# A change to a kernel

A Trainium2 kernel in raw Bass. Each change is traced through the code before it is run; then its result is given, and at the end why.

## The inputs

From the reference program:

~~~python
D_MODEL = 1024
BATCH = 1
SEQ = 256
DEPTH = 1
D_MIX = 2 * D_MODEL
ML_HEADS = 4
ML_DV = D_MODEL // ML_HEADS
ML_DQK = ML_DV // 2
ML_QK = ML_HEADS * ML_DQK
ML_WIDTH = ML_HEADS * ML_DV
SSM_WIDTH = D_MIX - ML_WIDTH
SSM_HEADDIM = 64
SSM_HEADS = SSM_WIDTH // SSM_HEADDIM
SSM_GROUPS = 4
SSM_STATE = 128
SSM_CONV_DIM = SSM_WIDTH + 2 * SSM_GROUPS * SSM_STATE
CONV_K = 5
CHUNK = 128
N_EXPERTS = 64
TOP_K = 8
N_EXPERT_GROUPS = 8
TOPK_GROUPS = 4
D_EXPERT = D_MODEL // 4
ROUTED_SCALE = 2.5
MOE_BLOCK = 512
LN_EPS = 1e-5
RMS_EPS = 1e-5
ALPHA = (2 * DEPTH) ** 0.25
BETA = (8 * DEPTH) ** -0.25
IN_SIZES = (ML_QK, ML_QK, ML_WIDTH, ML_WIDTH, 2 * ML_HEADS, 2 * ML_HEADS, SSM_WIDTH, SSM_CONV_DIM, 2 * SSM_HEADS)
IN_SCALES = (D_MODEL ** -0.5,) * 8 + (0.1 * D_MODEL ** -0.5,)
IN_SPLITS = tuple(int(s) for s in np.cumsum(IN_SIZES)[:-1])
D_IN_PROJ = sum(IN_SIZES)
kernel_name = 'hymba_mlstm_mamba2_moe_encoder_block'
~~~

The reference program's inputs, by name, type and shape:

~~~text
x: float32 [1, 256, 1024]
w_in: float32 [1, 1024, 6192]
ml_i_bias: float32 [1, 8]
ml_f_bias: float32 [1, 8]
ml_norm_w: float32 [1, 1024]
conv_w: float32 [1, 5, 2048]
conv_b: float32 [1, 2048]
dt_bias: float32 [1, 32]
a_log: float32 [1, 32]
d_skip: float32 [1, 16]
ssm_norm_w: float32 [1, 1024]
w_out: float32 [1, 2048, 1024]
ln1_g: float32 [1, 1024]
ln1_b: float32 [1, 1024]
w_router: float32 [1, 1024, 64]
router_bias: float32 [1, 64]
w_exp_gate: float32 [1, 64, 1024, 256]
w_exp_up: float32 [1, 64, 1024, 256]
w_exp_down: float32 [1, 64, 256, 1024]
w_sh_gate: float32 [1, 1024, 256]
w_sh_up: float32 [1, 1024, 256]
w_sh_down: float32 [1, 256, 1024]
ln2_g: float32 [1, 1024]
ln2_b: float32 [1, 1024]
~~~

## The kernel

This version passes the check below. Parts that the changes do not touch are left out, as marked.

~~~python
from contextlib import ExitStack
import concourse.bass as bass
from concourse import mybir
F32 = mybir.dt.float32
F32R = mybir.dt.float32r
BF16 = mybir.dt.bfloat16
I32 = mybir.dt.int32
ALU = mybir.AluOpType
ACT = mybir.ActivationFunctionType
AX_X = mybir.AxisListType.X
P = 128
D = 1024
S = 256
T = S // P
# ... lines 15 to 25 left out
E = 64
# ... lines 27 to 29 left out
FE = D // 4
# ... lines 31 to 33 left out
R = P // 2
# ... lines 35 to 47 left out
O_ST = O_QK + 8 * KIB
# ... lines 49 to 63 left out
UNIT = 8 * KIB
# ... lines 65 to 73 left out
STATIC = 8
STATIC_B = STATIC // 2
STATIC_AT = (0, 1, 3, 4)
BETWEEN = 2
# ... lines 78 to 82 left out
PARTS = 3
PLACES = 22
# ... lines 85 to 93 left out
def build(nc, a, out):
    ctx = ExitStack()
    with ctx:
# ... lines 97 to 100 left out
        arena = ctx.enter_context(nc.sbuf_tensor("arena", [P, O_END], F32))
        arena_at = nc.sbuf_base - 4 * O_END
        def rounded(name, off, *dims):
            assert arena_at % 32 == 0
            return nc.alloc_sbuf_tensor_at(name, [P, *dims], F32R, offset=arena_at + 4 * off)
        def at(off, *dims, rows=P):
# ... lines 107 to 112 left out
            elif len(dims) == 3:
# ... lines 114 to 116 left out
        bank = [ctx.enter_context(nc.psum_tensor(f"bank{i}", [P, 512], F32)) for i in range(8)]
        xT = at(O_XT, KD, S)
        unit = [at(O_RING + i * UNIT, UNIT) for i in range(RING_U)]
        PLACE_AT = [*[O_RING + i * UNIT for i in range(12)], *[O_W + i * UNIT for i in range(9)]]
        place = [*[at(o, UNIT) for o in PLACE_AT], apart[:, :]]
        assert len(place) == PLACES and UNIT == KD * 256 == 2 * D
        assert PLACE_AT[15:21] == [O_OH, O_Z, O_XS, O_HML, O_NRM, O_MORE] and PLACE_AT[9] == O_XT and PLACE_AT[11] + UNIT <= O_XBC
# ... lines 124 to 149 left out
        col_d = at(O_ROWS, S, rows=R)
        col_o = at(O_ROWS + S, S, rows=R)
        row_t = at(O_ROWS + 2 * S, S, rows=R)
        tmp = [at(O_W + i * S, S, rows=R) for i in range(16)]
        g_z, g_nz, g_u, g_w, g_r, g_s, g_s2, g_p, g_sp, g_dec, g_cum, g_x, g_it, g_m, g_tr, g_zero = tmp
        wgi = at(O_HML, KD, 2 * R)
# ... lines 156 to 175 left out
        y_hi = rounded("y_hi", O_ST, D)
        y_lo = rounded("y_lo", O_ST + D, D)
# ... lines 178 to 197 left out
        phhT = at(o_mo + 2 * P + 2 * FE, 2, P)
        hc = [at(O_V + i * KD * P, KD, P) for i in range(2)]
        job_part = packed("job_part", O_ROWS, T, NJ, 3)
        first_part = packed("first_part", O_ROWS + 432, T, STATIC, 3)
        first_rest = at(O_ROWS + 432 + 3 * STATIC, T, STATIC)
        assert 3 * T * NJ // 2 <= 432 and (3 + T) * STATIC <= 80
# ... lines 204 to 210 left out
        rc = small("rc", [R, RC])
# ... lines 212 to 214 left out
        gate_cols = small("gate_cols", [R, 4])
# ... lines 216 to 225 left out
        before = small("before", [P, P], BF16)
# ... lines 227 to 244 left out
        full = [sem(f"full{i}") for i in range(PLACES)]
        free = [sem(f"free{i}") for i in range(PLACES)]
# ... lines 247 to 251 left out
        tokT_read = sem("tokT_read")
# ... lines 253 to 256 left out
        table_ready = sem("table_ready")
        gate_table = sem("gate_table")
# ... lines 259 to 311 left out
        gather_ready = sem("gather_ready")
        gathered = sem("gathered")
        slotT_ready = sem("slotT_ready")
        slotT_read = sem("slotT_read")
# ... lines 316 to 319 left out
        hidT_read = sem("hidT_read")
        down_ready = sem("down_ready")
# ... lines 322 to 325 left out
        yhi_ready = sem("yhi_ready")
        ylo_ready = sem("ylo_ready")
# ... lines 328 to 331 left out
        STORES = ((slice(0, D),), (slice(0, 512), slice(512, D)))
        ML_BANK = [bank[i] for i in (6, 7, 4, 5)]
        GU = slice(0, KD * 512)
        DOWN = slice(KD * 512, KD * 512 + 2 * D)
# ... lines 336 to 340 left out
        assert MIXED[1][1] == OUNITS
# ... lines 342 to 348 left out
        assert W0 + 8 * 6 <= NJ
# ... lines 350 to 359 left out
        assert len(BATCHES) == FIRST_B and len(TURN) == TURN_B
        def static_at(b, turn):
            return turn is None and b in STATIC_AT
        def shared(b, turn):
            return b - SHARED_B if turn is None and SHARED_B <= b < SHARED_B + T else None
        def routed(b, turn):
            if turn is not None:
                return turn * TURN_B + (FIRST_B - T + b)
            return b - min(max(b - SHARED_B, 0), T)
# ... lines 369 to 378 left out
        def width(b, turn):
            if turn is None and b < FIRST_B:
                return BATCHES[b][1]
            return TURN[(b if turn is not None else b - FIRST_B) % TURN_B][1]
        def loads_of(b, turn):
            w = width(b, turn)
            if shared(b, turn):
                return []
            if closes(b, turn) or (turn is None and b < PAIRED_FROM):
                return [[(part, q)] for part in range(PARTS) for q in range(w)]
            if turn is not None or b < WHOLE_FROM:
                return [[(0, q), (1, q)] for q in range(w)] + [[(2, q)] for q in range(w)]
            return [[(part, q) for part in range(PARTS)] for q in range(w)]
        spot, order = {}, {}
        fills, signals = [0] * PLACES, [0] * PLACES
        c = 0
        def take(turn, b, whole):
            nonlocal c
            for i, third in enumerate(whole):
                at_c = c % PLACES
                if i == 0 or at_c == len(PLACE_AT) or PLACE_AT[at_c] != PLACE_AT[at_c - 1] + UNIT:
                    first = at_c
                    signals[first] += 1
                    order[turn is None, b].append([])
                order[turn is None, b][-1].append(third)
                spot[(turn is None, b) + third] = (at_c, fills[at_c], first, signals[first])
                fills[at_c] += 1
# ... lines 406 to 419 stand in the diff
        before_turns = [fills[:], signals[:]]
        for b in range(TURN_B):
            order[False, b] = []
            for whole in loads_of(b, 0):
                take(0, b, whole)
        for part in range(PARTS):
            spot[True, SHARED_B + 1, part, 0] = spot[True, SHARED_B, part, 0]
        turn_fills, turn_signals = [[n - m for n, m in zip(x, y)] for x, y in zip((fills, signals), before_turns)]
        def home(b, turn, part, q):
            return spot[turn is None, b, part, q][0]
        def uses(b, turn, part, q):
            i, n, _, _ = spot[turn is None, b, part, q]
            return n if turn is None else turn * turn_fills[i] + n
        def signal(b, turn, part, q):
            return full[spot[turn is None, b, part, q][2]]
        def landed(b, turn, part, q):
            _, _, i, n = spot[turn is None, b, part, q]
            return n * 16 if turn is None else (turn * turn_signals[i] + n) * 16
        LN2_AT, RESULT = c % PLACES, (c + 1) % PLACES
        ln2 = place[LN2_AT].rearrange("p (i n) -> p i n", i=2)
        ytmp = place[RESULT].rearrange("p (t n) -> p t n", t=T)
        assert all(home(TURN_B - 1, 0, part, q) not in (LN2_AT, RESULT) for part in range(PARTS) for q in range(LAST))
        block = ctx.enter_context(nc.Block())
        @block.sync
        def _(sp):
            for i in range(FIRST):
                k = slice(i * KD // FIRST, (i + 1) * KD // FIRST)
# ... lines 447 to 449 left out
            for u in range(1, UNITS):
# ... lines 451 to 458 left out
                    src = a["wc"][u]
                elif u < ZUNIT:
                    src = a["wn"][u - CUNITS]
                elif u < CUNITS + RUNITS:
                    src = a["wc"][CUNITS + u - ZUNIT]
                else:
                    c = (u - CUNITS - RUNITS) * UNIT
                    src = a["wo"][:, c:c + UNIT]
                sp.dma_start(unit[u % RING_U], src).then_inc(unit_full[u % RING_U], 16)
            number = [sp.alloc_register(f"number{q}") for q in range(4)]
            def third(e, part):
# ... lines 470 to 477 stand in the diff
                sp.dma_start(place[i], third(2 * s + q, part)).then_inc(signal(b, None, part, q), 16)
            def load_batch(b, turn):
                w = width(b, turn)
                jobs = {}
                for whole in order[turn is None, b]:
                    (part, q), n = whole[0], len(whole)
                    if closes(b, turn) and part > 0:
                        break
                    for p, _ in whole[::-1]:
                        if turn is not None or uses(b, turn, p, q):
                            sp.wait_ge(free[home(b, turn, p, q)], uses(b, turn, p, q))
                    src = a["ws"]
                    if shared(b, turn) is None:
# ... lines 491 to 495 left out
                    i = home(b, turn, part, q)
                    sp.dma_start(place[i] if n == 1 else at(PLACE_AT[i], n * UNIT),
                                 src[:, part * UNIT:(part + n) * UNIT]).then_inc(signal(b, turn, part, q), 16)
                if not closes(b, turn):
                    return
                for part in (1, 2):
                    for half in range(2):
                        c = slice(half * D, (half + 1) * D)
                        for q in range(w):
                            i = home(b, turn, part, q)
                            dst, src = place[i][:, c], third(jobs[q], part)[:, c]
                            if half == 0:
                                sp.wait_ge(free[i], uses(b, turn, part, q))
                                sp.dma_start(dst, src).then_inc(last_up if part == 1 else last_down, 16)
                            elif part == 1:
                                sp.dma_start(dst, src).then_inc(full[i], 16)
                for piece in range(2):
                    c = slice(D + piece * 512, D + (piece + 1) * 512)
                    for q in range(w):
# ... lines 515 to 521 stand in the diff
            load_first(8)
            sp.wait_ge(ssm_ready, 3)
            load_first(14)
            sp.wait_ge(ssm_ready, 4)
            load_first(13)
            sp.wait_ge(decay_exp, FAMS * NB)
            load_first(15)
            sp.wait_ge(y_ready, 1)
            load_first(16)
            load_first(19)
            for u in range(4):
                sp.wait_ge(mix_used, u + 1)
                load_first(u)
            load_first(12)
            sp.wait_ge(y_ssm, G)
            load_first(17)
            sp.wait_ge(mix_used, 5)
            load_first(4)
            sp.wait_ge(mix_used, OUNITS)
            for u in range(5, RING_U):
                load_first(u)
            sp.wait_ge(h_ready, 2 * T)
            load_first(10)
            sp.wait_ge(logit_ready, T)
            load_first(9)
            sp.wait_ge(misc_ready, M_H + 4)
# ... lines 548 to 557 stand in the diff
            with sp.Fori(0, n_turns) as j:
                for b in range(TURN_B):
                    load_batch(b, j)
            sp.wait_ge(free[LN2_AT], n_turns * turn_fills[LN2_AT] + before_turns[0][LN2_AT])
            sp.dma_start(place[LN2_AT], a["ln"][:, 2 * D:4 * D].to_broadcast([P, 2 * D])).then_inc(s_ln2, 16)
            for t in range(T):
                for i, c in enumerate(STORES[t]):
                    sp.wait_ge(out_ready[t], i + 1)
                    sp.dma_start(out[0, t * P:(t + 1) * P, c], ytmp[:, t, c]).then_inc(s_out, 16)
            sp.wait_ge(s_out, 16 * sum(len(c) for c in STORES))
        @block.gpsimd
        def _(pool):
# ... lines 570 to 618 left out
            halves = [slice(0, 512), slice(512, D)]
            for half in range(2):
                c = halves[half]
                pool.wait_ge(h_part0, 1 + half)
                nc.gpsimd.tensor_tensor(h_rest[:, c], h[:, 0, c], h_part[0][:, 0, c], ALU.subtract).then_inc(h_rest0, 1)
            for half in range(2):
                c = halves[half]
                pool.wait_ge(h_part1, 1 + half)
                nc.gpsimd.tensor_tensor(h_part[2][:, 0, c], h_rest[:, c], h_part[1][:, 0, c], ALU.subtract
# ... lines 628 to 635 left out
            def gate_split(parts, rest, src):
                pool_link(nc.gpsimd.tensor_copy(parts[:, :, :, 0], src))
                pool_link(nc.gpsimd.tensor_tensor(rest, src, parts[:, :, :, 0], ALU.subtract))
                pool_link(nc.gpsimd.tensor_copy(parts[:, :, :, 1], rest))
                nc.gpsimd.tensor_tensor(parts[:, :, :, 2], rest, parts[:, :, :, 1], ALU.subtract
# ... lines 641 to 646 left out
            gate_split(first_part, first_rest, gate[:, :, 0:STATIC])
            pool.wait_ge(gate_table, 1)
            gate_split(job_part, gateJ, gateJ)
        @block.tensor
        def _(pe):
            def bank_free(n):
                if n == 2:
                    pe.wait_ge(gate_read, 1)
                elif n > 2:
# ... lines 656 to 690 left out
            for n in range(CPAIR + 4, CPAIR + 8):
                project_unit(n)
                if n == CPAIR + 4:
                    pe.wait_ge(s_ident, 16)
                    pe.wait_ge(em_ready, 1)
                    ps = misc(M_COL)
                    for i, src in enumerate((g_tr, g_sp)):
                        for t in range(T):
                            mm = nc.tensor.transpose(ps[:, (2 * i + t) * R:(2 * i + t + 1) * R],
                                                     src[:, t * P:(t + 1) * P], ident[0:R, 0:R])
                    mm.then_inc(misc_ready, 1)
                    ps = misc(M_COL2)
                    for i, src in enumerate((col_d, col_o)):
                        for t in range(T):
                            mm = nc.tensor.transpose(ps[:, (2 * i + t) * R:(2 * i + t + 1) * R],
                                                     src[:, t * P:(t + 1) * P], ident[0:R, 0:R])
                    mm.then_inc(misc_ready, 1)
            pe.wait_ge(proj_evac, 4)
            for hd in range(H):
                ps = misc(M_ST + hd)
                for s in range(T):
                    mm = nc.tensor.matmul(ps[:, s * S:(s + 1) * S], kT[:, hd, s * P:(s + 1) * P], qT[:, hd, :],
# ... lines 713 to 719 left out
            for g in range(G):
                ps = misc(M_CB + g)
                for s in range(T):
                    mm = nc.tensor.matmul(ps[:, s * S:(s + 1) * S], xbc[:, g, s * P:(s + 1) * P],
# ... lines 724 to 726 left out
            for m in range(4):
                ps = misc(M_XS + m)
                t, half = m // 2, m % 2
                for j in range(4):
                    mm = nc.tensor.transpose(ps[:, j * P:(j + 1) * P],
# ... lines 732 to 754 left out
            for g in range(G):
# ... lines 756 to 766 left out
                for c in range(2):
                    ps = bank[6 + g % 2][:, c * S:(c + 1) * S]
                    for d, s, first, last in ((0, 0, True, False), (0, 1, False, False),
                                              (1, 0, False, False), (1, 1, False, True)):
                        for i in range(2):
                            j = 2 * c + i
                            rows_i = slice(i * HP, (i + 1) * HP)
                            if d == s:
                                to = ps[rows_i, :].rearrange("p (u t) -> p u t", u=T)
                                mv_w = both[d][:, :, j, :]
                            else:
                                to = ps[rows_i, s * P:(s + 1) * P]
                                mv_w = wf[2 if d == 0 else 3][:, j, :]
                            col = (4 * g + j) * HP
                            mm = nc.tensor.matmul(to, xdt[:, d, s, col:col + HP], mv_w, start=first, stop=last,
                                                  skip_group_check=True)
                mm.then_inc(ssm_ready, 1)
            def y_transpose(m):
                if m == 0:
                    pe.wait_ge(y_ready, 1)
                ps = misc(M_Y + m)
                for c in range(2):
                    for t in range(T):
                        col = (2 * m + c) * P
                        mm = nc.tensor.transpose(ps[:, (2 * c + t) * P:(2 * c + t + 1) * P],
# ... lines 792 to 812 left out
            for k in range(SPLIT_K):
# ... lines 814 to 817 left out
                if k == SQUARES_AFTER:
                    pe.wait_ge(consts_ready, 1)
                    pe.wait_ge(sq_sum, G)
                    for m in range(2):
                        ps = misc(M_SQ + m)
                        for i in range(2):
                            mm = nc.tensor.matmul(ps[:, i * S:(i + 1) * S], ones, zT[:, 4 * m + 2 * i, :],
# ... lines 825 to 830 left out
            def transposes(t):
                for half in range(2):
                    pe.wait_ge(h_ready, 2 * t + half + 1)
                    ps = misc(M_H + 2 * t + half)
                    for c in range(4):
                        mm = nc.tensor.transpose(ps[:, c * P:(c + 1) * P],
# ... lines 837 to 858 left out
            def ranks(t):
                pe.wait_ge(sel_bf, t + 1)
                to = bank[7][:, 0:E] if t == 0 else bank[3][:, 0:E]
                for i in range(t + 1):
                    mm = nc.tensor.matmul(to, (before if i == t else onesb)[:], selb[:, i, :],
# ... lines 864 to 875 left out
            for half in range(2):
                c = slice(half * 512, (half + 1) * 512)
# ... lines 878 to 884 left out
            for half in range(2):
                c = slice(half * 512, (half + 1) * 512)
# ... lines 887 to 909 left out
            def token_gates():
                pe.wait_ge(gates_done, T)
                pe.wait_ge(tokT_read, 1)
# ... lines 913 to 920 left out
            def job_tables():
                pe.wait_ge(perm_ready, 1)
                pe.wait_ge(tokT_read, 1)
# ... lines 924 to 930 left out
            def gate_tables():
                pe.wait_ge(tokT_read, 2)
                pe.wait_ge(chosen_ready, 1)
                for t in range(T):
                    mm = nc.tensor.matmul(bank[5][:, t * NJ:(t + 1) * NJ], gateT[:, t * P:(t + 1) * P], chosen,
                                          start=True, stop=True)
                mm.then_inc(rank_table, 1)
# ... lines 938 to 950 left out
                                              start=(i == 0), stop=(i == 2))
                mm.then_inc(gather_ready, 1)
            def scatter(t, v, halves=(0, 1), first=False):
                for part in (y_hi, y_lo):
                    for half in halves:
                        mm = nc.tensor.matmul(bank[4 + 2 * t + half][:, :], onehotT[v][:, t, :],
                                              part[:, half * 512:(half + 1) * 512],
                                              start=(first and part is y_hi), stop=False, skip_group_check=True)
                return mm
            pe.wait_ge(h_part2, 2 * T)
            pe.wait_ge(onehot_ready, 1)
# ... lines 962 to 972 stand in the diff
                m = P // w
                at_q = [[home(b, turn, part, q) for q in range(w)] for part in range(PARTS)]
                rows = [slice(q * m, (q + 1) * m) for q in range(w)]
                def gather_next():
                    t_next = shared(b + 1, turn)
# ... lines 978 to 985 stand in the diff
                        if half == 1 and not first:
                            pe.wait_ge(ylo_ready, n * 2 - 1)
                        if t_next is None:
# ... lines 989 to 996 stand in the diff
                    if k == 4 and closes(b, turn):
                        pe.wait_ge(last_up, (turn + 1) * (16 * LAST))
                    elif c == 0 or (k == 6 and closes(b, turn)):
                        for q in range(w):
                            pe.wait_ge(signal(b, turn, part, q), landed(b, turn, part, q))
                    if c == 0:
                        if first:
                            pe.wait_ge(gathered, part + 1)
                    if first and k == TABLES_K - 1:
                        token_tables()
                    if first and k == TABLES_K:
                        job_tables()
                        token_gates()
                    for q in range(w):
                        mm = nc.tensor.matmul(bank[0][rows[q], :], hc[v][:, k, rows[q]],
                                              place[at_q[part][q]][:, c:c + 512],
                                              start=(k == 0), stop=(k == KD - 1))
# ... lines 1014 to 1021 stand in the diff
                        c = column(b, turn)
                        early = static_at(b, turn)
                        table = first_part if early else job_part
                        pe.wait_ge(gate_parts, 1 if early else 2)
                        cols = slice(c, c + w) if turn is None else bass.ds(c, w)
                        for t in range(T):
                            tr = nc.tensor.matmul(bank[1][:, S:S + 3 * w].rearrange("p (q i) -> p q i", i=3),
                                                  onehotb[v][:, t, :], table[:, t, cols, :], start=(t == 0), stop=(t == T - 1))
# ... lines 1030 to 1047 stand in the diff
                    pe.wait_ge(gathered, p * 2 + 3)
                pe.wait_ge(hidden_ready, p + 1)
# ... lines 1050 to 1057 stand in the diff
                    pe.wait_ge(last_down, (turn + 1) * (16 * LAST))
# ... lines 1059 to 1071 stand in the diff
                            to, by = down_columns(ps, at_q[2][q], f, c, n)
                            mm = nc.tensor.matmul(to[rows[q]], phhT[:, f, rows[q]], by, start=(f == 0), stop=(f == 1))
                            if last and f == 1:
                                mm.then_inc(free[at_q[2][q]], 1)
                    return mm
                if t_all is not None:
                    for half in range(2):
                        for f in range(2):
                            to, by = down_columns(bank[4 + 2 * t_all + half], at_q[2][0], f, half * 512, 512)
                            mm = nc.tensor.matmul(to, phhT[:, f, :], by, start=False, stop=False,
                                                  skip_group_check=True)
                    if t_all != 0:
# ... lines 1084 to 1091 stand in the diff
                    pe.wait_ge(last_piece, (turn + 1) * (16 * LAST))
                    down(bank[0], 512, 256).then_inc(down_piece, 1)
                if flushes(b, turn):
                    pe.wait_ge(ylo_ready, n * 2 + 1)
                    for t in range(T):
                        scatter(t, v, (0,)).then_inc(moe_first, 1)
                if closes(b, turn):
                    for q in range(w):
                        pe.wait_ge(signal(b, turn, 2, q), landed(b, turn, 2, q))
                    down(bank[3], 768, 256, last=True)
                    pe.wait_ge(ylo_piece, turn + 1)
            for b in range(FIRST_B):
# ... lines 1104 to 1108 left out
            for piece in range(2):
                if piece:
                    pe.wait_ge(ylo_ready, n_turns * (2 * TURN_B) + 2 * (FIRST_B - T))
                c = slice(piece * 256, (piece + 1) * 256)
                for t in range(T):
                    nc.tensor.matmul(bank[5 + 2 * t][:, c], onehotT[LAST_V][:, t, :], y_hi[:, 512:][:, c],
                                     start=False, stop=False, skip_group_check=True)
                    mm = nc.tensor.matmul(bank[5 + 2 * t][:, c], onehotT[LAST_V][:, t, :], y_lo[:, 512:][:, c],
# ... lines 1117 to 1120 left out
        def _(act):
            for i in range(FIRST):
                k = slice(i * KD // FIRST, (i + 1) * KD // FIRST)
# ... lines 1124 to 1138 left out
            def decay_exps(fam, first=0, end=NB):
                for b, (d, s, t, diag) in list(enumerate(BLOCKS))[first:end]:
# ... lines 1141 to 1146 left out
                    for j in range(4):
                        ps = bank[2 + n % 2][:, j * P:(j + 1) * P]
# ... lines 1149 to 1152 left out
                        ex = nc.scalar.activation(ps, row, ACT.Exp,
# ... lines 1154 to 1220 left out
            H1 = [slice(0, 512), slice(512, D)]
# ... lines 1222 to 1227 left out
            roots(slice(0, 1), 2)
# ... lines 1229 to 1233 left out
            roots(slice(1, 2), 3)
# ... lines 1235 to 1244 left out
            def gather_copy(n, v, half):
                act.wait_ge(gather_ready, n)
                nc.scalar.activation(hc[v][:, 4 * half:4 * half + 4, :],
                                     bank[1 + half][:, :].rearrange("p (k c) -> p k c", k=4), ACT.Copy
                                     ).then_inc(gathered, 1)
            gather_copy(1, 0, 0)
            gather_copy(2, 0, 1)
            act.wait_ge(tokT_ready, 1)
            nc.scalar.activation(rkT[0:E, :], bank[3][0:E, 0:S], ACT.Copy).then_inc(tokT_read, 1)
            act.wait_ge(tokT_ready, 2)
            nc.scalar.activation(gateT, bank[3][0:E, S:2 * S], ACT.Copy).then_inc(tokT_read, 1)
            def expert_batch(b, turn, v):
                p = b if turn is None else turn * TURN_B + (FIRST_B + b)
# ... lines 1258 to 1264 stand in the diff
                    act.wait_ge(sh_gu, 1)
                else:
                    act.wait_ge(free[home(b, turn, 1, q)], uses(b, turn, 1, q) + 1)
# ... lines 1268 to 1281 stand in the diff
                    act.wait_ge(down_piece, turn + 1)
                    nc.scalar.activation(y_hi[:, 512:768], bank[0][:, 0:256], ACT.Copy).then_inc(yhi_piece, 1)
                act.wait_ge(free[home(b, turn, 2, q)], uses(b, turn, 2, q) + 1)
                if closes(b, turn):
                    nc.scalar.activation(y_hi[:, 768:D], bank[3][:, 0:256], ACT.Copy).then_inc(yhi_ready, 1)
                else:
                    nc.scalar.activation(y_hi[:, 512:D], bank[3][:, :], ACT.Copy).then_inc(yhi_ready, 1)
            for b in range(FIRST_B):
                expert_batch(b, None, b % 2)
            n_turns = act.value_load(rounds[0:1, 0:1], min_val=1, max_val=6)
            with act.Fori(0, n_turns) as j:
                for b in range(TURN_B):
                    expert_batch(b, j, (FIRST_B + b) % 2)
            roots(slice(0, T), 4)
        @block.vector
        def _(dve):
# ... lines 1298 to 1305 left out
            link(V.tensor_scalar(g_z, bank[0][0:R, 0:S], rc[:, 0:1], rc[:, 1:2], ALU.add, ALU.mult))
            V.tensor_copy(g_it, bank[0][R:2 * R, 0:S]).then_inc(gate_read, 1)
# ... lines 1308 to 1329 left out
            link(V.scalar_tensor_tensor(out=col_d, in0=g_it, scalar=rc[:, 7:8], in1=g_x, op0=ALU.add,
                                        op1=ALU.subtract))
            link(V.tensor_scalar(col_o, col_d, g0m[:], None, ALU.add))
            link(V.tensor_tensor_scan(g_m[0:RD, :], col_d[0:RD, :], col_d[0:RD, :], NEG, ALU.max, ALU.max))
            link(V.tensor_tensor_scan(g_m[RD:R, ::-1], col_d[RD:R, ::-1], col_d[RD:R, ::-1], NEG, ALU.max,
# ... lines 1335 to 1339 left out
            V.tensor_tensor(g_m, row_t, g_x, ALU.subtract).then_inc(em_arg, 1)
# ... lines 1341 to 1358 left out
            def weights(fam, between=()):
                if fam == 2:
                    dve.wait_ge(ml_ready, 16)
                elif fam > 2:
                    dve.wait_ge(ssm_ready, fam - 2)
                for b, (d, s, t, _) in enumerate(BLOCKS):
# ... lines 1365 to 1372 left out
                    if b < len(between):
                        other, c = between[b]
# ... lines 1375 to 1379 left out
            cols = bank[4][:, 0:4 * R].rearrange("p (i t d r) -> p i t d r", i=2, t=T, d=2)
# ... lines 1381 to 1383 left out
            cols = bank[5][:, 0:4 * R].rearrange("p (i d r) -> p i d r", i=2 * T, d=2)
# ... lines 1385 to 1407 left out
            for t in range(T):
                for hd in range(H):
                    for d in range(2):
                        ps = ML_BANK[n % 4]
                        dst = hml[:, t, hd * DV:(hd + 1) * DV]
                        dve.wait_ge(ml_ready, n + 1)
                        link(V.tensor_scalar(dcol[:, 0:1], ps[:, DV:DV + 1], em_col[:, t, d, hd:hd + 1], None, ALU.max))
                        link(V.scalar_tensor_tensor(out=dcol[:, 0:1], in0=ps[:, DV:DV + 1], scalar=-1.0,
                                                    in1=dcol[:, 0:1], op0=ALU.mult, op1=ALU.max))
                        link(V.reciprocal(dcol[:, 1:2], dcol[:, 0:1]))
                        if d == 0:
                            ins = V.tensor_scalar(dst, ps[:, 0:DV], dcol[:, 1:2], None, ALU.mult)
                        else:
                            ins = V.scalar_tensor_tensor(out=dst, in0=ps[:, 0:DV], scalar=dcol[:, 1:2], in1=dst,
# ... lines 1422 to 1460 left out
            rsqrt(slice(0, 8), 1)
# ... lines 1462 to 1504 left out
            def layer_norm():
                for t in range(T):
                    for half in range(2):
                        dve.wait_ge(mix_used, MIXED[t][half])
                        c = slice(half * 512, (half + 1) * 512)
# ... lines 1510 to 1515 left out
                    link(V.scalar_tensor_tensor(out=h[:, t, :], in0=h[:, t, :], scalar=mv[:, t, 0:1], in1=ln1[:, 0, :],
                                                op0=ALU.subtract, op1=ALU.mult))
                    rsqrt_of(t, 2 + t)
                    for half in range(2):
                        c = slice(half * 512, (half + 1) * 512)
# ... lines 1521 to 1582 left out
            V.tensor_scalar(n_narrow, every, wide, None, ALU.subtract)
# ... lines 1584 to 1589 left out
            V.tensor_scalar(pre_narrow, pre[:, 1:2], pre[:, 0:1], None, ALU.subtract)
# ... lines 1591 to 1596 left out
            link(V.tensor_scalar(past, pre[:, 2:3], held, float(NARROW), ALU.subtract, ALU.add))
            V.tensor_scalar(inside, pk_iota, first_wide, None, ALU.is_ge)
            V.scalar_tensor_tensor(out=shift_at, in0=first_wide, scalar=float(M), in1=first_rank, op0=ALU.mult, op1=ALU.add)
            link(V.scalar_tensor_tensor(out=narrow_at, in0=over, scalar=past, in1=pre_narrow, op0=ALU.mult, op1=ALU.add))
            V.scalar_tensor_tensor(out=wide_m, in0=pk_iota, scalar=end_wide, in1=inside, op0=ALU.is_lt, op1=ALU.mult)
            link(V.tensor_scalar(narrow_m, pk_iota, narrow_at, n_narrow, ALU.is_equal, ALU.mult))
            link(V.scalar_tensor_tensor(out=dist, in0=pk_steps, scalar=shift_at, in1=wide_m, op0=ALU.add, op1=ALU.mult))
            V.tensor_tensor(chosen_b[0:E, :], wide_m, narrow_m, ALU.add)
            V.scalar_tensor_tensor(out=shift_b[0:E, :], in0=narrow_m, scalar=narrow_off, in1=dist, op0=ALU.mult,
                                   op1=ALU.add).then_inc(perm_ready, 1)
            V.tensor_tensor(chosen, wide_m, narrow_m, ALU.add).then_inc(chosen_ready, 1)
            one_hot(1, 1, 2, rk, slice(2, 4))
            dve.wait_ge(rank_table, 1)
# ... lines 1610 to 1615 stand in the diff
                w = width(b, turn)
                m = P // w
                is_routed = shared(b, turn) is None
                if is_routed:
                    dve.wait_ge(slotT_ready, n + 1)
                    for q in range(w):
                        V.tensor_reduce(gcol[q * m:(q + 1) * m, :], bank[1][q * m:(q + 1) * m, S + 3 * q:S + 3 * q + 3],
                                        AX_X, ALU.add)
                    V.tensor_copy(onehotT[v][:], bank[1][:, 0:S].rearrange("p (t s) -> p t s", t=T)
                                  ).then_inc(slotT_read, 1)
                after = b + 2
                if shared(after, turn) is None:
                    w2 = width(after, turn)
                    c = column(after, turn)
                    table = rk if static_at(after, turn) else rkJ
                    one_hot(p + 2, v, w2, table, slice(c, c + w2) if turn is None else bass.ds(c, w2))
                dve.wait_ge(silu_done, p + 1)
                if is_routed:
# ... lines 1634 to 1645 stand in the diff
                    for t in range(T):
                        dve.wait_ge(moe_first, turn * T + (T + t + 1))
                        V.bn_stats(stat[:, 2 * t, :], bank[4 + 2 * t][:, :])
                    dve.wait_ge(yhi_piece, turn + 1)
                    rest_of_y(slice(512, 768), bank[0][:, 0:256]).then_inc(ylo_piece, 1)
                dve.wait_ge(yhi_ready, n * 2 + 2)
                if closes(b, turn):
                    rest_of_y(slice(768, D), bank[3][:, 0:256]).then_inc(ylo_ready, 1)
                else:
                    rest_of_y(slice(512, D), bank[3][:, :]).then_inc(ylo_ready, 1)
            for b in range(FIRST_B):
                expert_batch(b, None, b % 2)
# ... lines 1658 to 1670 left out
            def centre(t):
                for half in range(2):
                    c = slice(half * 512, (half + 1) * 512)
                    ins = V.scalar_tensor_tensor(out=ytmp[:, t, c], in0=bank[4 + 2 * t + half][:, :],
                                                 scalar=mv[:, t, 0:1], in1=ln2[:, 0, c], op0=ALU.subtract,
# ... lines 1676 to 1679 left out
            rsqrt(slice(0, T), 4)
# ... lines 1681 to 1688 left out
def layout(**v):
# ... lines 1690 to 1699 left out
    wgi = np.zeros((D, 2, R), f)
    rc = np.zeros((R, RC), f)
    rc[:, 2] = NEG
    for d in range(2):
        m = slice(RD * d + ML0, RD * d + ML0 + H)
        s = slice(RD * d, RD * d + SH)
# ... lines 1706 to 1718 left out
    out["wgi"] = wgi.reshape(KD, P, 2 * R).transpose(1, 0, 2)
# ... lines 1720 to 1727 left out
    def expert(gate, up, down):
# ... lines 1729 to 1731 left out
        first = dn[:, :, 0:2].transpose(0, 1, 3, 2, 4)
        return np.concatenate([gu.transpose(0, 2, 1, 3, 4).reshape(n, P, KD * 512), first.reshape(n, P, D),
# ... lines 1734 to 1748 left out
    pk[:STATIC, 0] = -M
# ... lines 1750 to 1775 left out
~~~

## The check

Each version is built for the chip and then run in the instruction-level simulator with its race detector on. The run must end, and the outputs must be finite and agree with the reference within bounds. A version can fail by a data race, a semaphore race, a deadlock, NaN or inf, wrong values, a read of memory that it has not written, or a refusal by the build. The simulator fills memory that was never written with NaN and refuses most reads of bytes that still belong to an earlier tile.

## Change 1, to the kernel above

~~~diff
--- before.py
+++ after.py
@@ -406,14 +406,17 @@
                 c += 1
         for b in range(FIRST_B):
             order[True, b] = []
-        static_loads = [(b, whole) for b in STATIC_AT for whole in loads_of(b, None)]
-        for b, whole in static_loads[:PLACES]:
-            take(None, b, whole)
-        for whole in loads_of(BETWEEN, None):
+        static_loads = [(b, part, q) for b, part in ((0, 0), (0, 1), (1, 0), (1, 1), (0, 2), (1, 2))
+                        for q in range(2)]
+        static_loads += [(b, part, q) for b in STATIC_AT[2:] for part in range(PARTS) for q in range(2)]
+        for b, part, q in static_loads:
+            take(None, b, [(part, q)])
+        between = loads_of(BETWEEN, None)
+        for whole in between[:-2]:
             take(None, BETWEEN, whole)
-        c = 2 * PLACES
-        for b, whole in static_loads[PLACES:]:
-            take(None, b, whole)
+        c = 2 * PLACES + 2
+        for whole in between[-2:]:
+            take(None, BETWEEN, whole)
         for b in range(STATIC_AT[-1] + 1, FIRST_B):
             for whole in loads_of(b, None):
                 take(None, b, whole)
@@ -470,8 +473,8 @@
                 src = a["we"][e] if isinstance(e, int) else a["we"][bass.ds(e, 1)].rearrange("o p n -> (o p) n")
                 return src[:, part * UNIT:(part + 1) * UNIT]
             def load_first(c):
-                s, part, q = c // 6, c % 6 // 2, c % 2
-                b = STATIC_AT[s]
+                b, part, q = static_loads[c]
+                s = STATIC_AT.index(b)
                 i = home(b, None, part, q)
                 if uses(b, None, part, q):
                     sp.wait_ge(free[i], uses(b, None, part, q))
@@ -515,7 +518,7 @@
                         i = home(b, turn, 2, q)
                         dst, src = place[i][:, c], third(jobs[q], 2)[:, c]
                         sp.dma_start(dst, src).then_inc(last_piece if piece == 0 else full[i], 16)
-            assert [home(STATIC_AT[c // 6], None, c % 6 // 2, c % 2) for c in range(PLACES)] == list(range(PLACES))
+            assert [home(b, None, part, q) for b, part, q in static_loads[:PLACES]] == list(range(PLACES))
             for c in range(20, PLACES):
                 load_first(c)
             sp.wait_ge(decay_exp, 4 * NB)
@@ -548,10 +551,10 @@
             sp.wait_ge(h_part2, 2 * T)
             load_first(11)
             load_first(18)
+            for c in range(PLACES, PARTS * STATIC):
+                load_first(c)
             sp.wait_ge(eid_ready, 1)
             load_batch(BETWEEN, None)
-            for c in range(PLACES, PARTS * STATIC):
-                load_first(c)
             for b in range(STATIC_AT[-1] + 1, FIRST_B):
                 load_batch(b, None)
             n_turns = sp.value_load(rounds[0:1, 0:1], min_val=1, max_val=6)
@@ -962,11 +965,37 @@
             for half in range(2):
                 gather_of(1, half).then_inc(gather_ready, 1)
             prefixes()
+            def down_columns(ps, i, f, c, n):
+                if c < 512:
+                    return ps[:, 0:n], place[i][:, f * 512:(f + 1) * 512]
+                w_f = place[i][:, D:2 * D].rearrange("p (j f n) -> p j f n", j=2, f=2)[:, :, f, :]
+                if n == 512:
+                    return ps[:, :].rearrange("p (j n) -> p j n", j=2), w_f
+                return ps[:, 0:n], w_f[:, c // 256 - 2, :]
+            def down_first():
+                pe.wait_ge(hidT_read, 1)
+                pe.wait_ge(gathered, 4)
+                pe.wait_ge(tokT_read, 2)
+                for q in range(2):
+                    pe.wait_ge(signal(0, None, 2, q), landed(0, None, 2, q))
+                for half in range(2):
+                    for f in range(2):
+                        for q in range(2):
+                            i = home(0, None, 2, q)
+                            m = slice(q * R, (q + 1) * R)
+                            to, by = down_columns(bank[2 + half], i, f, half * 512, 512)
+                            mm = nc.tensor.matmul(to[m], phhT[:, f, m], by, start=(f == 0), stop=(f == 1))
+                            if half == 1 and f == 1:
+                                mm.then_inc(free[i], 1)
+                    if half == 0:
+                        mm.then_inc(down_ready, 1)
             def batch(b, turn, v):
                 p = b if turn is None else turn * TURN_B + (FIRST_B + b)
                 n = routed(b, turn)
                 first = turn is None and b == 0
                 t_all = shared(b, turn)
+                second = turn is None and b == 1
+                late = turn is None and b <= BETWEEN
                 scatters = not first and shared(b - 1, turn) is None
                 left = (1,) if turn is not None and b == 0 else (0, 1)
                 w = width(b, turn)
@@ -978,8 +1007,10 @@
                     if t_next is None:
                         pe.wait_ge(onehot_ready, routed(b + 1, turn) + 1)
                     pe.wait_ge(gathered, p * 2 + 2)
-                    if first:
-                        pe.wait_ge(slotT_read, 1)
+                    if second:
+                        pe.wait_ge(hidT_read, p + 1)
+                    elif late:
+                        pe.wait_ge(slotT_read, n + 1)
                     else:
                         pe.wait_ge(hidT_read, p)
                     for half in range(2):
@@ -989,8 +1020,9 @@
                             gather(1 - v, half)
                         else:
                             gather_all(t_next, half)
+                if not late:
+                    gather_next()
                 if not first:
-                    gather_next()
                     pe.wait_ge(hidden_ready, p)
                 for k in range(KD):
                     part, c = k // 4, k % 4 * 512
@@ -1014,8 +1046,9 @@
                         if k % 4 == 3 and t_all != 0:
                             mm.then_inc(free[at_q[part][q]], 1)
                     if k == 4 and t_all is None:
-                        if not first:
-                            pe.wait_ge(gathered, p * 2 + 3)
+                        if late and not first:
+                            pe.wait_ge(hidT_read, p)
+                        pe.wait_ge(gathered, p * 2 + (2 if late else 3))
                         for t in range(T):
                             nc.tensor.matmul(bank[1][:, t * P:(t + 1) * P], onehotb[v][:, t, :], identb[:],
                                              start=True, stop=True)
@@ -1030,18 +1063,18 @@
                         tr.then_inc(slotT_ready, 1)
                 if t_all == 0:
                     mm.then_inc(sh_gu, 1)
-                if scatters:
+                if second:
+                    down_first()
+                elif scatters:
                     pe.wait_ge(ylo_ready, n * 2)
-                    if turn is None and b == 1:
-                        pe.wait_ge(table_ready, 1)
-                        pe.wait_ge(gate_table, 1)
-                    scatter(0, 1 - v, left, turn is None and b == 1)
+                    scatter(0, 1 - v, left)
                 elif not first:
                     residual(b - SHARED_B - 1)
-                if first:
+                if late and not second:
                     gather_next()
-                    gate_tables()
-                    pe.wait_ge(gathered, 3)
+                    if first:
+                        gate_tables()
+                    pe.wait_ge(gathered, p * 2 + 3)
                 if t_all is None:
                     pe.wait_ge(slotT_read, n + 1)
                 else:
@@ -1050,8 +1083,20 @@
                 for f in range(2):
                     mm = nc.tensor.transpose(bank[1][:, f * P:(f + 1) * P], phh[:, f * P:(f + 1) * P], ident[:])
                 mm.then_inc(hidT_ready, 1)
-                if scatters:
-                    scatter(1, 1 - v, left, turn is None and b == 1)
+                if first:
+                    return
+                if second:
+                    pe.wait_ge(table_ready, 1)
+                    pe.wait_ge(gate_table, 1)
+                    pe.wait_ge(ylo_ready, 1)
+                    for t in range(T):
+                        scatter(t, 0, (0,), True)
+                    gather_next()
+                    pe.wait_ge(ylo_ready, 2)
+                    for t in range(T):
+                        scatter(t, 0, (1,), True)
+                elif scatters:
+                    scatter(1, 1 - v, left)
                 pe.wait_ge(hidT_read, p + 1)
                 pe.wait_ge(gathered, p * 2 + 4)
                 if closes(b, turn):
@@ -1059,13 +1104,6 @@
                 else:
                     for q in range(w):
                         pe.wait_ge(signal(b, turn, 2, q), landed(b, turn, 2, q))
-                def down_columns(ps, i, f, c, n):
-                    if c < 512:
-                        return ps[:, 0:n], place[i][:, f * 512:(f + 1) * 512]
-                    w_f = place[i][:, D:2 * D].rearrange("p (j f n) -> p j f n", j=2, f=2)[:, :, f, :]
-                    if n == 512:
-                        return ps[:, :].rearrange("p (j n) -> p j n", j=2), w_f
-                    return ps[:, 0:n], w_f[:, c // 256 - 2, :]
                 def down(ps, c, n, last=False):
                     for f in range(2):
                         for q in range(w):
@@ -1084,8 +1122,6 @@
                         mm.then_inc(free[at_q[2][0]], 1)
                     return
                 down(bank[2], 0, 512).then_inc(down_ready, 1)
-                if first:
-                    pe.wait_ge(tokT_read, 2)
                 if not closes(b, turn):
                     down(bank[3], 512, 512, last=True)
                 if closes(b, turn):
@@ -1258,7 +1294,9 @@
                 q = width(b, turn) - 1
                 n = routed(b, turn)
                 first = turn is None and b == 0
-                if not first:
+                second = turn is None and b == 1
+                late = turn is None and b <= BETWEEN
+                if not late:
                     gather_copy(p * 2 + 3, 1 - v, 0)
                     gather_copy(p * 2 + 4, 1 - v, 1)
                 if shared(b, turn) == 0:
@@ -1268,14 +1306,20 @@
                 if not first:
                     act.wait_ge(hidden_ready, p)
                 nc.scalar.activation(psg, bank[0][:, 0:FE], ACT.Silu).then_inc(silu_done, 1)
+                if second:
+                    y_copies(0, None)
+                if late:
+                    gather_copy(p * 2 + 3, 1 - v, 0)
+                    gather_copy(p * 2 + 4, 1 - v, 1)
                 if first:
-                    gather_copy(3, 1, 0)
-                    gather_copy(4, 1, 1)
                     act.wait_ge(rank_table, 2)
                     nc.scalar.activation(gateJ, bank[5][:, 0:T * NJ].rearrange("p (t q) -> p t q", t=T), ACT.Copy
                                          ).then_inc(gate_table, 1)
-                if shared(b, turn) is not None:
-                    return
+                if shared(b, turn) is None and not first:
+                    y_copies(b, turn)
+            def y_copies(b, turn):
+                n = routed(b, turn)
+                q = width(b, turn) - 1
                 act.wait_ge(down_ready, n + 1)
                 nc.scalar.activation(y_hi[:, 0:512], bank[2][:, :], ACT.Copy).then_inc(yhi_ready, 1)
                 if closes(b, turn):
@@ -1610,6 +1654,8 @@
             V.tensor_copy(eid[0:1, :], bank[4][0:1, T * NJ:(T + 1) * NJ]).then_inc(eid_ready, 1)
             V.tensor_copy(rkJ, bank[4][:, 0:T * NJ].rearrange("p (t q) -> p t q", t=T)).then_inc(table_ready, 1)
             dve.wait_ge(table_ready, 1)
+            def rest_of_y(c, ps):
+                return V.tensor_tensor(y_lo[:, c], ps, y_hi[:, c].bitcast(F32), ALU.subtract)
             def expert_batch(b, turn, v):
                 p = b if turn is None else turn * TURN_B + (FIRST_B + b)
                 n = routed(b, turn)
@@ -1634,12 +1680,16 @@
                     dve.wait_ge(slotT_read, n + 1)
                 V.scalar_tensor_tensor(out=phh, in0=psg, scalar=gcol if is_routed else 1.0 / ALPHA, in1=bank[0][:, FE:2 * FE],
                                        op0=ALU.mult, op1=ALU.mult).then_inc(hidden_ready, 1)
+                if turn is None and b == 1:
+                    dve.wait_ge(yhi_ready, 1)
+                    rest_of_y(slice(0, 512), bank[2][:, :]).then_inc(ylo_ready, 1)
                 dve.wait_ge(hidT_ready, p + 1)
                 V.tensor_copy(phhT, bank[1][:, 0:2 * P].rearrange("p (f s) -> p f s", f=2)).then_inc(hidT_read, 1)
-                if not is_routed:
+                if turn is None and b == 1:
+                    dve.wait_ge(yhi_ready, 2)
+                    rest_of_y(slice(512, D), bank[3][:, :]).then_inc(ylo_ready, 1)
+                if not is_routed or (turn is None and b == 0):
                     return
-                def rest_of_y(c, ps):
-                    return V.tensor_tensor(y_lo[:, c], ps, y_hi[:, c].bitcast(F32), ALU.subtract)
                 dve.wait_ge(yhi_ready, n * 2 + 1)
                 rest_of_y(slice(0, 512), bank[2][:, :]).then_inc(ylo_ready, 1)
                 if closes(b, turn):
~~~

### Trace

1. Hunks in order.
- Placement: `static_loads` becomes explicit single thirds. `BETWEEN` is split into `between[:-2]` and `between[-2:]`, with `c = 2 * PLACES + 2` between them.
- `load_first` indexes the list, and the place assert follows it.
- SP: the loads `range(PLACES, PARTS * STATIC)` move ahead of `eid_ready`.
- PE: `down_columns` is hoisted and `down_first` is new (banks 2 and 3, `phhT`, `free`, `down_ready`). `second` and `late` are new.
- PE `gather_next`: its waits change, and for late batches it moves after the k loop.
- PE k == 4: the waits become `hidT_read` and `gathered`. The first batch returns after its hidden transposes. The second batch scatters batch 0 by halves.
- ACT: gather copies of late batches follow the silu, and `y_copies` is split out.
- DVE: `rest_of_y` of batch 0 moves into batch 1.

2. Do the places stay consistent? Entries c = 0..11 are (0,0), (0,1), (1,0), (1,1), (0,2), (1,2), each for q = 0 and 1. Batch 3 takes 12..17 and batch 4 takes 18..23, so (4,2,q) falls on places 0 and 1 with use 1. The first 22 homes are 0..21, as the assert asks. At c = 24, with w = 4 for `BETWEEN`, parts 0 and 1 of batch 2 take places 2..9. Part 2 takes places 10 and 11 for q = 0 and 1; then c = 46 and 46 % 22 = 2, so for q = 2 and 3 it takes places 2 and 3 with use 2. Batch 5 starts at place 4. Later pairs that cross 11/12, 20/21 or 21/0 are cut by the `PLACE_AT` test in `take`.

3. Can SP block for ever? Entries 22 and 23 wait for `free[0]` and `free[1]` at 1, which PE gives at k == 3 of batch 0. Batch 2 part 2 waits for `free[2]` at 2. Those increments are (0,1,0), then (2,0,0) at k == 3 of batch 2. That needs only part 0, already sent by the same queue, so SP moves on. `full[2]` reaches 32 for (2,0) and 48 for (2,2). The second load is issued only after PE consumed the first, so the counts cannot mix. ACT's wait for (2,2,3) is `free[3]` at 3: (0,1,1), (2,0,1), (2,2,3). It agrees.

4. Batch 0 on PE, p = 0, n = 0, v = 0. At k = 4, `gathered` at 2 protects bank 1. After k = 7, `gather_next` waits for `onehot_ready` 2, `gathered` 2 and `slotT_read` 1, then writes banks 1 and 2 and raises `gather_ready` to 3 and 4. `gate_tables` follows, then `gathered` 3, `slotT_read` 1, `hidden_ready` 1 and the transposes into bank 1. Then `if first: return`. That return skips `pe.wait_ge(hidT_read, p + 1)` and `pe.wait_ge(gathered, p * 2 + 4)`, the latter being `gathered` 4.

5. Does batch 1 regain `gathered` 4 before it reads the second half of `hc[1]`? ACT writes `hc[1][:, 4:8, :]` in `gather_copy(4, 1, 1)`, whose increment takes `gathered` to 4. In batch 1, `if not late: gather_next()` is false, so the `gathered` p * 2 + 2 = 4 wait formerly ahead of the loop is absent. The only wait ahead is `hidden_ready` 1. k = 0..3 read `hc[1][:, 0:4]`, covered by `gathered` 3. At k = 4 the printed waits are `signal(1, None, 1, q)` for DMA data and, under `if first:`, `gathered`. `first` is false. The matmul then reads `hc[v][:, 4, rows[q]]`. Only after it, in `if k == 4 and t_all is None`, come `hidT_read` 1 and `gathered` 1 * 2 + 2 = 4. That is late for both q matmuls of k = 4.

6. Could another edge carry the order? ACT runs silu with `silu_done` 1, then `gather_copy` 3, then 4, then the `rank_table` wait and `gate_table`. DVE's phh needs `silu_done` 1 and `slotT_read` 1, both independent of copy 4, so `hidden_ready` 1 does not imply it. `gathered` 3 is met by copy 3 alone. The weights at places 6 and 7 come from SP, whose printed waits before those loads (`mix_used` and earlier) precede this stage. `gate_table` is after copy 4, but PE waits for it only after batch 1's hidden transposes. `down_first` waits for `gathered` 4 after the whole k loop. PE and ACT are unsynchronised except by semaphores, as the Trainium skill's architecture page states, so nothing printed orders the ACT write against the k = 4 read. The left-out `one_hot` body could add a DVE wait, but its call for batch 2 overwrites the `onehotb[0]` slot and has no printed tie to the fourth copy.

7. Batch 1, the remainder. `down_first` writes bank 2, then bank 3, with `hidT_read` 1 guarding `phhT`; gather half 1 in bank 2 was read by `gathered` 4, and `tokT_read` 2 guards bank 3. ACT gives `silu_done` 2, copies bank 2 (`yhi_ready` 1), and waits for the place 9 `free` at 1 before bank 3 (`yhi_ready` 2). DVE makes `hidden_ready` 2 before waiting for `yhi_ready` 1, then `ylo_ready` 1. PE transposes, waits for `ylo_ready` 1, scatters half 0, gathers behind `hidT_read` 2, then waits for `ylo_ready` 2. No cycle appears. ACT's copies 5 and 6 precede `down_ready` 2, which PE raises after `gathered` 6. This also runs through.

8. PSUM and buffer reuse there: DVE rewrites `phhT` only at `hidT_ready` 2, after `down_first` in PE order. `onehotT[0]` is rewritten at `slotT_ready` 3, after batch 0's scatters. Banks 4..7 get their first scatter with `start` on `y_hi`, after `table_ready` and `gate_table`, so the tables have been read out. These close.

9. Batch 2, p = 2: `gathered` 6 was waited for before batch 1's down, so its k = 4 read of `hc[0]` is ordered. Its `gather_next` uses `slotT_read` 3 and `ylo_ready` 3. Batch 3 is not late and waits for `gathered` 8 before its loop. The hole is confined to batch 1.

10. Weighing: counts and places agree and no deadlock shows. The fault is the k = 4 matmul of batch 1 reading `hc[1][:, 4, :]` while ACT's fourth gather copy has no ordering before it. In time the copy will probably finish during k = 0..3, so values would likely be right, yet the accesses stay unordered. The forecast is a data race reported by the detector.

Verdict before the run: it fails with a data race (chance of passing: 12 in 100).

### Result

The version failed with a data race.

~~~text
RaceCondition: Single-core race (core 0)
READ(arena) without proper synchronization with prior op WRITE(arena) which is Activation instruction #206, but this READ is only synchronized with Activation instructions through #205.
Prior Instruction I-5716 : ACT Activation wait:S[gather_ready]>=4 out=[dt.float32@arena_set+30272:[[54088, 128], [1, 512]]] in=[dt.float32@bank2_set:[[512, 128], [1, 512]], 0, 1, 0] func=ActivationFunctionType.Copy  update:S[gathered]++1
Current Instruction I-2345 :  PE Matmult wait:S[full7]>=16 out=[dt.float32@bank0_set:[[512, 64], [1, 512]]] in=[dt.float32@arena_set+12288:[[54088, 128], [1, 512]], dt.float32@arena_set+30272:[[54088, 128], [1, 64]]] start_tensor_calc=False stop_tensor_calc=False tile_size=(128, 64) tile_position=(0, 0) 
~~~

## Trying a fix

Steps 5 and 6 found it: Activation #206 is the fourth gather copy, into `hc[1]`'s second half; I-2345 is batch 1's k = 4 matmul, waiting on `full7` but synchronised only through #205. Batch 1 needs `gathered` 4 before that read; the existing `c == 0` wait extends naturally.

~~~diff
--- before.py
+++ after.py
@@ -1033,6 +1033,6 @@
                             pe.wait_ge(signal(b, turn, part, q), landed(b, turn, part, q))
                     if c == 0:
-                        if first:
-                            pe.wait_ge(gathered, part + 1)
+                        if first or second:
+                            pe.wait_ge(gathered, p * 2 + part + 1)
                     if first and k == TABLES_K - 1:
                         token_tables()
~~~

Batch 0 keeps counts 1 and 2; batch 1 waits for 3 at k = 0 and 4 at k = 4, ahead of both matmuls. Both gathers were issued in batch 0, and the fourth copy needs nothing from batch 1, so no cycle arises. Batch 2 already has `gathered` 6, and later batches wait in `gather_next`. The remaining risk is a second fault that the early stop hid, in the moved scatters or in left-out lines. Chance of passing: 85 in 100.

The patched version passed the check.

The run confirms that the wait cures the fault: the race is gone and no further one showed; the patched version was not run on a chip. Nothing of the change is given up. Of the two counts added for batch 1, 3 at k = 0 is already met, as batch 0 passed `pe.wait_ge(gathered, p * 2 + 3)` before its hidden transposes; 4 does the work. After it, batch 1's later wait for 4 orders nothing new. No other printed place needs mending.

## Why change 1 failed

The rule, from the Trainium skill's architecture page: engines run in parallel and only semaphores order them. Before the change, `if not first: gather_next()` waited for `gathered` at `p * 2 + 2` ahead of batch 1's k loop; `if not late:` dropped that. Batch 0's own `pe.wait_ge(gathered, p * 2 + 4)`, also for 4, would have ordered the read too, but `if first: return` now skips it. A chip has no edge here either.

The trace in hindsight. Step 5 decided it, by setting k = 4's waits against `gathered` 4. Step 6 closed off `silu_done`, `hidden_ready`, `gathered` 3 and `gate_table` as indirect orders. Both hold.

Step 6 left the unprinted `one_hot` body open; the message settles that it supplies no order.

The pass of the patched version showed, in the simulator, no deadlock and no fault in places or bank reuse. Step 10's remark that the copy probably finishes in time stays an estimate.

To carry over. When a prefetch is moved or an early return is added, list the semaphore waits that the old path passed and the new one does not. Then check that the write of each part of the prefetched buffer is still ordered before its first read, by a wait on its own count or through a chain of other waits, and not merely by a wait that comes after that read.
